# A change to a kernel

A Trainium2 kernel in raw Bass. Each change is traced through the code before it is run; then its result is given, and at the end why.

## The inputs

From the reference program:

~~~python
D_MODEL = 1024
BATCH = 1
SEQ = 1024
DEPTH = 2
N_HEADS_A = 8
HEAD_DIM_A = 64
ROT_DIM = HEAD_DIM_A // 4
ROPE_THETA = 500000.0
DILATED_BRANCHES = ((128, 1), (512, 4), (2048, 16))
N_HEADS_B = 4
DV_B = 128
DK_B = DV_B // 2
GATE_RANK = 16
GATE_TAU = 16.0
GLA_CHUNK = 64
D_SGU = D_MODEL
N_GROUPS_C = 8
GROUP_C = D_SGU // N_GROUPS_C
SGU_CHUNK = 128
D_FF = 2816
CONV_W = 3
A_WIDTH = N_HEADS_A * HEAD_DIM_A
B_QK = N_HEADS_B * DK_B
B_V = N_HEADS_B * DV_B
AB_SPLITS = (A_WIDTH, A_WIDTH, A_WIDTH, B_QK, B_QK, B_V, B_V, GATE_RANK)
W_IN_AB = 3 * A_WIDTH + 2 * B_QK + 2 * B_V + GATE_RANK
NEG = -1e30
EPS = 1e-6
kernel_name = 'hybrid_dilated_gla_sgu_convffn'
_drawn_inputs = setup_inputs
def setup_inputs(seed: int = 0) -> dict:
    key = jax.random.key(seed)
    ks = jax.random.split(key, 24)
    f32 = jnp.float32
    n_even = (DEPTH + 1) // 2
    n_odd = DEPTH // 2
    out_scale = (2 * DEPTH) ** -0.5
    def normal(k, shape, scale):
        return jax.random.normal(k, shape, f32) * scale
    def gain(k, shape):
        return 1.0 + 0.02 * jax.random.normal(k, shape, f32)
    x = normal(ks[0], (BATCH, SEQ, D_MODEL), 1.0)
    positions = (jnp.arange(SEQ, dtype=jnp.int32)[None, :]
                 + jax.random.randint(ks[1], (BATCH, 1), 0, 4096, dtype=jnp.int32))
    return {
        'x': x,
        'positions': positions,
        'norm_mix': gain(ks[2], (DEPTH, D_MODEL)),
        'norm_ffn': gain(ks[3], (DEPTH, D_MODEL)),
        'w_in_ab': normal(ks[4], (n_even, D_MODEL, W_IN_AB), D_MODEL ** -0.5),
        'w_gate_up': normal(ks[5], (n_even, GATE_RANK, B_QK), GATE_RANK ** -0.5),
        'b_gate_up': normal(ks[6], (n_even, B_QK), 0.1),
        'g_out_b': gain(ks[7], (n_even, DV_B)),
        'w_out_ab': normal(ks[8], (n_even, D_MODEL, D_MODEL), D_MODEL ** -0.5 * out_scale),
        'w_in_c': normal(ks[9], (n_odd, D_MODEL, 2 * D_SGU), D_MODEL ** -0.5),
        'g_sgu': gain(ks[10], (n_odd, D_SGU)),
        'w_spatial': normal(ks[11], (n_odd, N_GROUPS_C, SGU_CHUNK, SGU_CHUNK), SGU_CHUNK ** -0.5),
        'b_spatial': 1.0 + normal(ks[12], (n_odd, N_GROUPS_C, SGU_CHUNK), 0.05),
        'w_out_c': normal(ks[13], (n_odd, D_SGU, D_MODEL), D_SGU ** -0.5 * out_scale),
        'w_up': normal(ks[14], (DEPTH, D_MODEL, 2 * D_FF), D_MODEL ** -0.5),
        'conv_w': normal(ks[15], (DEPTH, CONV_W, 2 * D_FF), CONV_W ** -0.5),
        'conv_b': normal(ks[16], (DEPTH, 2 * D_FF), 0.01),
        'w_down': normal(ks[17], (DEPTH, D_FF, D_MODEL), D_FF ** -0.5 * out_scale),
        'norm_final': gain(ks[18], (D_MODEL,)),
    }
def setup_inputs(seed=0):
    import zlib
    import numpy as np
    out = dict(_drawn_inputs(seed))
    spreads = {}
    factors = {'norm_mix': 4.26,
     'norm_ffn': 5.096,
     'b_gate_up': 5.397,
     'g_out_b': 8.0,
     'g_sgu': 8.0,
     'b_spatial': 3.925,
     'conv_b': 8.0,
     'norm_final': 2.896}
    for name, (base, spread) in spreads.items():
        noise = np.random.default_rng([zlib.crc32(name.encode()), seed]).standard_normal(out[name].shape)
        drawn = base * np.exp(spread * noise) if base else spread * noise
        out[name] = jnp.asarray(drawn.astype(out[name].dtype))
    for name, factor in factors.items():
        out[name] = (out[name] * factor).astype(out[name].dtype)
    return out
~~~

## The kernel

This version passes the check below. Parts that the changes do not touch are left out, as marked.

~~~python
from collections import namedtuple
from contextlib import ExitStack
import numpy as np
import concourse.bass as bass
from concourse import mybir
F32 = mybir.dt.float32
F32R = mybir.dt.float32r
I32 = mybir.dt.int32
U32 = mybir.dt.uint32
ALU = mybir.AluOpType
ACT = mybir.ActivationFunctionType
P = 128
D = 1024
S = 1024
# ... lines 15 to 20 left out
NCH = S // CH
# ... lines 22 to 25 left out
EPS = 1e-6
# ... lines 27 to 63 left out
def build(nc, xT, pos, consts, logmul, gains, wgu, bgu, wgl, w_in, w_out, w_u, w_v, w_outc, wsT, bsp,
          w_up, w_dn, conv, outT):
    with ExitStack() as ctx:
# ... lines 67 to 117 left out
        b_k = [sb("b_k0", 88, [P, S]), sb("b_k1", scr[0], [P, S])]
        b_q = [sb("b_q0", 92, [P, S]), sb("b_q1", scr[1], [P, S])]
        b_cum, b_e = sb("b_cum", scr[2], [P, S]), sb("b_e", scr[3], [P, S])
# ... lines 121 to 125 left out
        b_st = sb("b_st", 144, [P, NCH, P])
        b_att = sb("b_att", 172, [P, S])
        b_v = sb("b_v", 180, [P, S])
# ... lines 129 to 178 left out
        class Bsem:
            def __init__(self):
                self.ready = sem("b_result_ready")
                self.free = sem("b_result_taken")
# ... lines 183 to 185 left out
                self.min = sem("b_min")
# ... lines 187 to 189 left out
                self.state = sem("b_state")
                self.zero = sem("b_scores_zeroed")
                self.osq = [sem("b_out0_squared"), sem("b_out1_squared")]
                self.oe = [sem("b_out0_ln_exp"), sem("b_out1_ln_exp")]
                self.o = [sem("b_out0_steps"), sem("b_out1_steps")]
        B = Bsem()
        class Asem:
            def __init__(self):
                self.half = sem("a_first_half_projected")
                self.vt = sem("a_v_transposed")
                self.free = sem("a_proj_taken")
# ... lines 201 to 268 left out
        class Csem:
            def __init__(self):
# ... lines 271 to 279 left out
                self.ready = sem("c_result_ready")
                self.free = sem("c_result_taken")
# ... lines 282 to 413 left out
        def _(pool):
            def split(parity, loaded, slot, done, *free):
                pool.wait_ge(s_wdma[parity], loaded)
                for s_free, count in free:
# ... lines 418 to 423 left out
            def plain(n, slot, *free):
                split(n % 2, 16 * (n // 2 + 1), slot, n + 2, *free)
            def looped(n0, i, per, slot, *free):
                split(n0 % 2, i * (8 * per) + 16 * (n0 // 2 + 1), slot, i * per + (n0 + 2), *free)
# ... lines 428 to 439 left out
            def ffn(F, layer, res, norm):
# ... lines 441 to 451 left out
                for p in range(1, FT):
# ... lines 453 to 474 left out
                    pool.tensor_tensor(sums[:, 1, :], a21, a22, ALU.add).then_inc(F.sum.sem, 1)
# ... lines 476 to 486 left out
                    pool.wait_ge(*past(F.draw[n % 4], 16 * (n // 4 + 1)))
                    if n < 8:
                        pool.wait_ge(*past(F.prod, products(FT - 1, (P2, P5, P3, P4)[n // 2])))
                    else:
                        pool.wait_ge(*past(F.dk, n - 7))
                    pool.tensor_tensor(down_weight(w_hi, n), down_raw(n), ones[:, 0:1].to_broadcast([P, HALF]), ALU.mult
                                       ).then_inc(F.dhi.sem, 1)
                    pool.wait_ge(*past(F.dhi, n + 1))
                    pool.tensor_tensor(down_weight(w_lo, n), down_raw(n), down_weight(w_hi, n).bitcast(F32),
                                       ALU.subtract).then_inc(F.dlo.sem, 1)
            ffn(f0, 0, R_F0, norms[1])
            for t in range(4):
                plain(N_V + t, SLOT[t], past(f0.dk, DOWN - 6 + 2 * t))
            for t in range(4):
                plain(N_V + 4 + t, SLOT[t], (C.slot, t + 1) if t < 3 else (s_proj, R_V + ST))
            for m in range(KT):
                plain(N_CU + m, CU_SLOT[m % 2], (C.slot, 4 + m) if m < 2 else (s_proj, R_CU + m - 1))
            plain(N_WOC, WOC_SLOT[0], (C.slot, 6))
            plain(N_WOC + 1, WOC_SLOT[1], (s_proj, R_CU))
            with pool.Fori(0, (KT - 2) // 2) as i:
                for t in range(2):
                    looped(N_WOC + 2 + t, i, 2, WOC_SLOT[t], (s_proj, i * 2 + (R_WOC + t + 1)))
            ffn(f1, 1, R_F1, norms[3])
        def kv_col(c):
# ... lines 511 to 519 stand in the diff
        PROJECTED = ("k", "q", "v", "r")
        def b_index(kind, bp, a=0):
            return [r[:3] for r in B_SEQ].index((kind, bp, a))
        def b_out(kind, bp, a=0):
            slot = B_SEQ[b_index(kind, bp, a)][3]
            return ps[:, 2 * slot:2 * slot + 2, :].rearrange("p b n -> p (b n)")
        def b_count(kind, bp, a=0):
            n = b_index(kind, bp, a)
            projected = sum(r[0] in PROJECTED for r in B_SEQ[:n + 1])
            return (s_proj, projected) if kind in PROJECTED else (B.ready, n + 1 - projected)
        def b_taken(n):
            kind, bp, a, _ = B_SEQ[n]
            if kind == "kv":
                return B.state, 31 * bp + min(8 * (a + 1) + 1, 31)
            return B.free, sum(r[0] != "kv" for r in B_SEQ[:n + 1])
        def out_guess(bp, h):
            return b_kd if h == 0 else (b_qe, glT)[bp]
        UNITS = 16 * NHP
        V0, V1, T0, T1, K0, Q0, K1, Q1 = range(8)
        def unit(U):
            return U // 16, U % 16 // 2, U % 2
        def groups(qt):
            return range(0, qt + 1, 4)
        def groups_before(U):
            return sum(len(groups(unit(v)[1])) for v in range(U))
        PIECES = ((5, 5, 4, 4, 4, 4, 3, 3, 3, 3, 2, 2, 2, 2, 2, 2),) * 2 + (
                  (4, 4, 4, 4, 3, 3, 3, 3, 2, 2, 2, 2, 2, 2, 1, 1), (2, 2, 2, 2) + (0,) * 12)
        WO_START = 7
        def pieces_of(U):
            hp, u = U // 16, U % 16
            target, first = (hp + 1, 0) if hp < NHP - 1 else (hp, 50 - sum(PIECES[hp]))
            first += sum(PIECES[hp][:u])
            return [(target, first + j) for j in range(PIECES[hp][u])]
        def parts_of(U):
            last = (7, 15, 16, 17, 25, 33, 41, 49)
            return [(target, last.index(j)) for target, j in pieces_of(U) if j in last]
        WO_ORDER = (4, 5, 6, 7, 0, 1, 2, 3)
        @block.tensor
        def _(pe):
            def cross(out_of, act_hi_k, act_lo_k, wh, wl, k, first, last):
                out = out_of
                ins = None
                for h in range(2):
# ... lines 563 to 594 left out
            def b_project(kind, bp, a=0):
                slot_free(kind, bp, a)
                tile = N_B + 6 * bp + {"k": 0, "q": 1, "v": 2, "r": 4}[kind] + a
                project(b_out(kind, bp, a), tile % 2, tile + 1)
            def gate(bp):
                slot_free("g", bp)
                pe.wait_ge(B.glt, 1)
                pe.wait_ge(s_tab, 16 * 6)
                for st in range(ST):
                    ins = pe.matmul(b_out("g", bp)[:, st * P:(st + 1) * P], glT[0:17, st * P:(st + 1) * P],
                                    wgu_sb[0:17, bp * P:(bp + 1) * P], start=True, stop=True)
                ins.then_inc(B.ready, 1)
            def cumulate(bp):
                slot_free("cum", bp)
                pe.wait_ge(B.la, bp + 1)
                for st in range(ST):
                    ins = pe.matmul(b_out("cum", bp)[:, st * P:(st + 1) * P], b_la[:, st, :], cst[:, C_U:C_U + P],
                                    start=True, stop=True)
                ins.then_inc(B.ready, 1)
            def kd_transposes(bp):
                slot_free("kd", bp)
                pe.wait_ge(B.dec, 6 * bp + 2)
                for st in range(ST):
                    ins = pe.transpose(b_out("kd", bp)[:, st * P:(st + 1) * P], b_kd[:, st * P:(st + 1) * P], ident)
                ins.then_inc(B.ready, 1)
            def bv_transposes(bp, h):
                slot_free("vt", bp, h)
                pe.wait_ge(*b_taken(b_index("v", bp, h)))
                for st in range(ST):
                    ins = pe.transpose(b_out("vt", bp, h)[:, st * P:(st + 1) * P], b_vt[:, h, st * P:(st + 1) * P], ident)
                ins.then_inc(B.ready, 1)
            def chunk_kv(bp, g):
                slot_free("kv", bp, g)
                pe.wait_ge(*b_taken(b_index("vt", bp, 1)))
                for c in range(4 if g < 3 else 3):
                    n = 4 * g + c
                    rows = slice(CH * (n % 2), CH * (n % 2) + CH)
                    col = kv_col(c)
                    ins = pe.matmul(b_out("kv", bp, g)[:, col:col + 256], b_kdn[rows, n // 2, :], b_vn[rows, n // 2, :],
                                    start=True, stop=True)
                ins.then_inc(B.ready, 1)
            def chunk_scores(bp):
                slot_free("att", bp, 0)
                slot_free("att", bp, 1)
                pe.wait_ge(B.dec, 6 * bp + 6)
                for st in range(ST):
                    cols = slice(st * P, (st + 1) * P)
                    for h in range(2):
                        rows = slice(64 * h, 64 * h + 64)
                        ins = pe.matmul(b_out("att", bp, h)[:, cols], b_k[bp][rows, cols], b_q[bp][rows, cols],
                                        start=True, stop=True)
                        if st == ST - 1:
                            ins.then_inc(B.ready, 1)
            def chunk_out(bp):
                slot_free("o", bp, 0)
                slot_free("o", bp, 1)
                pe.wait_ge(B.state, 31 * bp + 31)
                pe.wait_ge(*b_taken(b_index("att", bp, 1)))
                for st in range(ST):
# ... lines 654 to 657 left out
                    for n in (2 * st, 2 * st + 1):
                        for h in range(2):
                            rows = slice(64 * h, 64 * h + 64)
                            ins = pe.matmul(b_out("o", bp, h)[:, n * CH:(n + 1) * CH], b_st[rows, n, :],
                                            b_qe[rows, n * CH:(n + 1) * CH], start=False, stop=True, skip_group_check=True)
                            if n == NCH - 1:
                                ins.then_inc(B.ready, 1)
            def out_squares(bp, h):
                slot_free("ss", bp, h)
                pe.wait_ge(B.osq[h], bp + 1)
                t = b_v if h == 0 else b_att
                for c in range(2):
                    ins = pe.matmul(b_out("ss", bp, h)[:, c * HALF:(c + 1) * HALF], ones[:], t[:, c * HALF:(c + 1) * HALF],
                                    start=True, stop=True)
                ins.then_inc(B.ready, 1)
            pe.wait_ge(s_wgl, 1)
            for k in range(KT + 1):
                if k < KT:
                    pe.wait_ge(*past(norms[0].lo, k + 1))
                    ins = cross(ps[0:16, 2:4, :].rearrange("p b n -> p (b n)"), act_hi[:, k, :], act_lo[:, k, :],
                                wgl_hi[:, k, :], wgl_lo[:, k, :], k, k == 0, k == KT - 1)
                    if k == KT - 1:
                        ins.then_inc(B.gl, 1)
                if k == 1:
                    pe.wait_ge(s_wsplit, N_B + 1)
                if k >= 1:
                    wcols = slice((k - 1) * P, k * P)
                    ins = cross(b_out("k", 0), act_hi[:, k - 1, :], act_lo[:, k - 1, :], w_hi[:, 0, wcols],
                                w_lo[:, 0, wcols], k - 1, k == 1, k == KT)
            ins.then_inc(s_proj, 1)
            pe.wait_ge(s_setup, 1)
            sum_squares(norms[0], slot2(2))
            b_project("q", 0)
            pe.wait_ge(*past(norms[0].var, 1))
            b_project("v", 0, 0)
            gate(0)
            b_project("v", 0, 1)
            cumulate(0)
            b_project("r", 0, 0)
            kd_transposes(0)
# ... lines 698 to 712 stand in the diff
            b_project("r", 1, 0)
            kd_transposes(1)
            bv_transposes(1, 0)
            bv_transposes(1, 1)
            b_project("r", 1, 1)
            def half_tile(hp, t, h, bank, k):
                n = N_A + 3 * hp + t
                if k == 0:
                    pe.wait_ge(s_wsplit, n + 1)
                out, cols, wcols = ps[:, bank, :], slice(h * HALF, (h + 1) * HALF), slice(k * P, (k + 1) * P)
                pe.matmul(out, w_hi[:, n % 2, wcols], act_hi[:, k, cols], start=(k == 0), stop=False)
                pe.matmul(out, w_hi[:, n % 2, wcols], act_lo[:, k, cols], start=False, stop=False)
                ins = pe.matmul(out, w_lo[:, n % 2, wcols], act_hi[:, k, cols], start=False, stop=(k == KT - 1))
                if k == KT - 1:
                    ins.then_inc(A.half if h == 0 else s_proj, 1)
            def v_transposes(hp, h):
                pe.wait_ge(A.free, 6 * hp + 1 + h)
                for st in range(4 * h, 4 * h + 4):
                    ins = pe.transpose(ps[:, h, (st % 4) * P:(st % 4 + 1) * P], a_vt[:, st * P:(st + 1) * P], ident)
                ins.then_inc(A.vt, 1)
            def piece(hp, j):
                if j < 16:
                    part, k = j // 8, j % 8
                elif j < 18:
                    part, k = T0 + j - 16, 0
                else:
                    part, k = K0 + (j - 18) // 8, (j - 18) % 8
                if part == V0 or part == V1:
                    if k == 0 and hp:
                        pe.wait_ge(A.free, 6 * hp - 1 + part)
# ... lines 743 to 749 left out
                else:
                    if k == 0:
                        pe.wait_ge(A.free, 6 * hp + 3 + part - K1)
# ... lines 753 to 811 left out
            for g in range(3):
                chunk_kv(1, g)
            pe.wait_ge(*b_taken(b_index("kd", 1)))
            for j in range(8):
                piece(0, j)
            chunk_kv(1, 3)
# ... lines 818 to 858 left out
            def residual(O, base, first):
                for m in range(first, KT):
                    if m >= 4:
                        pe.wait_ge(O.added, m - 3)
                    elif O is WOC:
                        pe.wait_ge(C.free, 13 + m)
# ... lines 865 to 1026 left out
            def c_u(r, m):
                if r >= 4:
                    pe.wait_ge(C.free, r - 3)
# ... lines 1030 to 1036 left out
            for g in range(KT):
                r = 2 + g
                if r >= 4:
                    pe.wait_ge(C.free, r - 3)
                for n in range(ST):
                    ins = pe.matmul(slot2(r)[:, n * P:(n + 1) * P], vs[:, g, n, :], wst[:, g, :], start=True, stop=True)
                ins.then_inc(C.ready, 1)
# ... lines 1044 to 1048 left out
        def _(dve):
            def carry_wait(j):
                dve.memset(carry[:, j:j + 1], 0.0)
            def norm_var(norm, psum):
                dve.wait_ge(*past(norm.sum, 1))
                dve.tensor_scalar(sq[:, 0, :], psum, 1.0 / D, EPS, ALU.mult, ALU.add).then_inc(norm.var.sem, 1)
            def norm_refine(norm):
# ... lines 1056 to 1061 left out
                dve.scalar_tensor_tensor(rstd[:], v, 1.5, rstd[:], ALU.add, ALU.mult).then_inc(norm.rstd.sem, 1)
            def accumulate(norm, k):
# ... lines 1064 to 1068 left out
                dve.tensor_tensor(acc[:], acc[:], sq[:, k % 2, :], ALU.add).then_inc(norm.acc.sem, 1)
# ... lines 1070 to 1090 left out
            def angles():
# ... lines 1092 to 1094 left out
                step(dve.tensor_scalar(r_n[:], r_a[:], 1.0 / TWO_PI, MAGIC, ALU.mult, ALU.add))
                step(dve.tensor_scalar(r_n[:], r_n[:], -MAGIC, None, ALU.add))
            def reduce_angles():
                for part in PI_PARTS:
                    step(dve.scalar_tensor_tensor(r_a[:], r_n[:], -part, r_a[:], ALU.mult, ALU.add))
                step(dve.tensor_scalar(r_a[:], r_a[:], 3.1415925, -3.1415925, ALU.min, ALU.max))
            def rope_tables():
                dve.wait_ge(s_rope_a, 2)
                step(dve.scalar_tensor_tensor(ropeC[:], r_r[:], -2.0, r_r[:], ALU.mult, ALU.mult))
                step(dve.scalar_tensor_tensor(ropeC[:], ropeC[:], 1.0, rstd[:], ALU.add, ALU.mult))
                step(dve.scalar_tensor_tensor(ropeS[:], ropeS[:], cst[:, C_SGN:C_SGN + 1], rstd[:], ALU.mult, ALU.mult))
            def ready(kind, bp, a=0):
                dve.wait_ge(*b_count(kind, bp, a))
                return b_out(kind, bp, a)
            def chunks(t):
                return t.rearrange("p (n c) -> p n c", c=CH)
            def at(t, c):
                return chunks(t)[:, :, c:c + 1].to_broadcast([P, NCH, CH])
            def take_kq(kind, bp):
                out = (b_k if kind == "k" else b_q)[bp]
                dve.tensor_tensor(out[:], ready(kind, bp), rstd[:], ALU.mult).then_inc(B.free, 1)
            def take_bv(bp, h):
                if bp:
                    dve.wait_ge(*b_count("vt", bp - 1, 1))
                dve.tensor_tensor(b_vt[:, h, :], ready("v", bp, h), rstd[:], ALU.mult).then_inc(B.free, 1)
            def log_sigmoid(bp):
                g = ready("g", bp)
                dve.tensor_scalar(b_cum[:], g, 0.0, None, ALU.min).then_inc(B.min, 1)
                dve.wait_ge(B.min, bp + 1)
                dve.scalar_tensor_tensor(b_e[:], b_cum[:], 2.0, g, ALU.mult, ALU.subtract).then_inc(B.free, 1)
            def log_decay(bp):
                dve.wait_ge(B.e, 6 * bp + 2)
                dve.tensor_tensor(b_la[:].rearrange("p a b -> p (a b)"), b_cum[:], b_e[:], ALU.subtract).then_inc(B.la, 1)
            def decays(bp):
                dve.tensor_copy(b_cum[:], ready("cum", bp)).then_inc(B.free, 1)
                dve.wait_ge(*b_taken(b_index("cum", bp)))
                dve.tensor_tensor(chunks(b_e[:]), at(b_cum[:], CH - 1), chunks(b_cum[:]), ALU.subtract).then_inc(B.dec, 1)
                dve.wait_ge(B.e, 6 * bp + 3)
                dve.tensor_tensor(b_kd[:], b_k[bp][:], b_e[:], ALU.mult).then_inc(B.dec, 1)
                dve.wait_ge(B.dec, 6 * bp + 2)
# ... lines 1135 to 1140 stand in the diff
                dve.tensor_tensor(oT[:, 4 + 2 * bp + h, :], ready("r", bp, h), rstd[:], ALU.mult).then_inc(B.free, 1)
            def take_by_position(bp):
                dve.tensor_copy(b_kdn[:].rearrange("p a b -> p (a b)"), ready("kd", bp)).then_inc(B.free, 1)
                for h in range(2):
                    dve.tensor_copy(b_vn[:, :, h * P:(h + 1) * P], ready("vt", bp, h).rearrange("p (a b) -> p a b", b=P)
                                    ).then_inc(B.free, 1)
            def scan(bp, g):
                if g == 0:
                    dve.memset(b_st[:, 0, :], 0.0).then_inc(B.state, 1)
# ... lines 1150 to 1158 stand in the diff
            def zero_scores(bp):
                dve.wait_ge(B.state, 31 * bp + 31)
                dve.memset(b_att[:], 0.0).then_inc(B.zero, 1)
                dve.memset(b_cum[:], 0.0).then_inc(B.zero, 1)
                dve.wait_ge(B.zero, 2 * bp + 2)
            def mask_scores(bp, h):
                out, att = ready("att", bp, h), b_att if h == 0 else b_cum
                for c in range(ST):
                    ins = dve.copy_predicated(att[:, c * P:(c + 1) * P], cst[:, C_M64:C_M64 + P].bitcast(U32),
                                              out[:, c * P:(c + 1) * P])
                ins.then_inc(B.free, 1)
            def take_bo(bp, h):
                dve.tensor_copy((b_k if h == 0 else b_q)[bp][:], ready("o", bp, h)).then_inc(B.free, 1)
            def out_var(bp, h):
                v = b_e if h == 0 else b_v
                dve.tensor_scalar(v[:], ready("ss", bp, h), 1.0 / P, EPS, ALU.mult, ALU.add).then_inc(B.free, 1)
            def out_step(bp, h, step):
                v, y, o = b_e if h == 0 else b_v, out_guess(bp, h), (b_k if h == 0 else b_q)[bp]
                c0 = 5 * bp
                if step == 0:
                    dve.wait_ge(B.oe[h], 2 * bp + 2)
                    dve.scalar_tensor_tensor(v[:], v[:], -0.5, y[:], ALU.mult, ALU.mult).then_inc(B.o[h], 1)
                    return
                dve.wait_ge(B.o[h], c0 + step)
                if step == 1:
                    dve.tensor_tensor(v[:], v[:], y[:], ALU.mult).then_inc(B.o[h], 1)
                elif step == 2:
                    dve.scalar_tensor_tensor(y[:], v[:], 1.5, y[:], ALU.add, ALU.mult).then_inc(B.o[h], 1)
                elif step == 3:
                    dve.wait_ge(B.osq[h], bp + 1)
                    dve.scalar_tensor_tensor(o[:], o[:], gain[:, G_OUT:G_OUT + 1], y[:], ALU.mult, ALU.mult).then_inc(B.o[h], 1)
                else:
                    dve.wait_ge(B.silu, 2 * bp + h + 1)
                    r = oT[:, 4 + 2 * bp + h, :]
                    dve.tensor_tensor(r, o[:], r, ALU.mult).then_inc(B.o[h], 1)
            take_kq("k", 0)
            take_kq("q", 0)
            take_bv(0, 0)
            log_sigmoid(0)
# ... lines 1198 to 1230 stand in the diff
                cols = slice(h * HALF, (h + 1) * HALF)
                if h == 0:
                    dve.wait_ge(A.half, 3 * hp + 1)
                    if hp:
                        dve.wait_ge(A.vn, 2 * hp)
                else:
                    dve.wait_ge(s_proj, R_A + 3 * hp + 1)
                dve.tensor_tensor(a_vt[:, cols], ps[:, h, :], rstd[:, cols], ALU.mult).then_inc(A.free, 1)
            def rope(hp, is_q, h, stage):
                cols, n = slice(h * HALF, (h + 1) * HALF), 4 * hp + 2 * h + is_q
                psum = ps[:, is_q, :]
                hi, lo = ((a_qh[hp % 2], a_ql[hp % 2]) if is_q else (a_kh[hp % 2], a_kl[hp]))
                sh, out = a_sh[hp > 0][:, 0:HALF], a_sh[hp > 0][:, HALF:S]
                if stage == 0:
                    if h == 0:
                        dve.wait_ge(A.half, 3 * hp + 2 + is_q)
                    else:
                        dve.wait_ge(s_proj, R_A + 3 * hp + 2 + is_q)
                    if n:
                        dve.wait_ge(A.rope, 5 * n)
                    dve.stream_shuffle(sh, psum, [(j + 8) % 16 if j < 16 else j for j in range(32)]).then_inc(A.rope, 1)
                    dve.tensor_tensor(out, psum, ropeC[:, cols], ALU.mult).then_inc(A.free, 1)
                    dve.wait_ge(A.rope, 5 * n + 1)
                    dve.tensor_tensor(sh, sh, ropeS[:, cols], ALU.mult).then_inc(A.rope, 1)
                    return
                dve.wait_ge(A.free, 6 * hp + 3 + 2 * h + is_q)
                dve.wait_ge(A.rope, 5 * n + 2)
                dve.tensor_tensor(out, out, sh, ALU.add).then_inc(A.rope, 1)
# ... lines 1259 to 1262 left out
            def top(U):
# ... lines 1264 to 1269 left out
                dve.tensor_tensor_reduce(a_s[:, U % 3, 0:keys], slot2(1 + U % 2)[:, 0:keys], lmul[:, S - keys:S],
                                         -A_SCALE, 1e30, ALU.add, ALU.min, tiny[:, 8 + U % 4:9 + U % 4]).then_inc(A.max, 1)
# ... lines 1272 to 1297 left out
            for g in range(3):
                scan(1, g)
            take_part(0, V0)
            scan(1, 3)
# ... lines 1302 to 1315 left out
            for U in range(UNITS):
# ... lines 1317 to 1321 left out
                if U < 5:
                    for n in (2 * U, 2 * U + 1):
                        out_step(1, 1 - n // 5, n % 5)
# ... lines 1325 to 1337 left out
            def residual(O, res, norm, F, layer):
# ... lines 1339 to 1360 left out
                for m in range(KT):
# ... lines 1362 to 1364 left out
                    dve.tensor_tensor(x[:, m, :], x[:, m, :], slot2(m), ALU.add).then_inc(O.added, 1)
# ... lines 1366 to 1384 left out
            def ffn(F, layer, norm, nxt, last):
# ... lines 1386 to 1388 left out
                def taps(p, t):
# ... lines 1390 to 1392 left out
                    dve.scalar_tensor_tensor(fc[:, 1:S], fz[:, t, 0:S - 1], cw[:, layer, tile, 1:2], fc[:, 1:S],
                                             ALU.mult, ALU.add).then_inc(F.tap.sem, 1)
                    dve.wait_ge(*past(F.tap, 2 * tile + 1))
                    dve.scalar_tensor_tensor(fc[:, 2:S], fz[:, t, 0:S - 2], cw[:, layer, tile, 0:1], fc[:, 2:S],
                                             ALU.mult, ALU.add).then_inc(F.tap.sem, 1)
                def gate(p):
                    dve.wait_ge(*past(F.tap, 4 * p + 4))
                    dve.wait_ge(*past(F.silu, p + 1))
                    if p >= 2:
                        dve.wait_ge(*past(F.kept[p % 2], 16 * (p // 2)))
                    elif p == 0:
                        for m in range(4, 6):
                            dve.wait_ge(s_x[m], 48 + 32 * layer)
                    dve.tensor_tensor(gst[:, p % 2, :], fs[:], slot2(3), ALU.mult).then_inc(F.gated.sem, 1)
# ... lines 1407 to 1412 left out
                def pair(p):
                    dve.wait_ge(*past(F.prod, products(p, P2)))
                    dve.wait_ge(*past(F.snap, 3 * p - 2))
                    dve.tensor_tensor(fz[:, 0, 0:HALF], ps[:, 3, :], snap[:, 0, :], ALU.add).then_inc(F.ev.sem, 1)
                    gate(p - 1)
# ... lines 1418 to 1421 left out
                    dve.tensor_tensor(fz[:, 1, HALF:S], ps[:, p % 2, :], snap[:, 2, :], ALU.add).then_inc(F.ev.sem, 1)
# ... lines 1423 to 1427 left out
                    dve.tensor_tensor(fz[:, 0, HALF:S], ps[:, 2, :], snap[:, 1, :], ALU.add).then_inc(F.ev.sem, 1)
# ... lines 1429 to 1436 left out
                def add(m):
# ... lines 1438 to 1441 left out
                    dve.tensor_tensor(x[:, m, :], x[:, m, :], slot2(m), ALU.add).then_inc(F.xadd.sem, 1)
# ... lines 1443 to 1449 left out
                gate(FT - 1)
                for n in range(3, DOWN):
                    g_low(n)
                    if n == FT + 4:
                        for m in range(4):
                            add(m)
# ... lines 1456 to 1461 left out
                for m in range(4, KT):
                    add(m)
# ... lines 1464 to 1475 left out
            dve.tensor_tensor(v8, sums[:, 0:8], sums[:, 8:16], ALU.add).then_inc(C.t, 1)
            dve.wait_ge(C.t, 1)
            dve.tensor_scalar(v8, v8, 1.0 / D, EPS, ALU.mult, ALU.add).then_inc(C.t, 1)
# ... lines 1479 to 1483 left out
            dve.scalar_tensor_tensor(y8, t8, 1.5, y8, ALU.add, ALU.mult).then_inc(C.t, 1)
# ... lines 1485 to 1487 left out
            def c_scale(r, m):
# ... lines 1489 to 1491 left out
                dve.tensor_tensor(cz[:, m % 2, :], slot2(r), rstd[:], ALU.mult).then_inc(C.free, 1)
# ... lines 1493 to 1498 left out
            for g in range(KT):
                r = 2 + g
                dve.wait_ge(C.ready, g + 1)
                dve.scalar_tensor_tensor(vs[:, g, :, :], slot2(r).rearrange("p (a b) -> p a b", b=P),
                                         gain[:, G_SGU + g:G_SGU + g + 1],
                                         bspb[:, None, g * P:(g + 1) * P].to_broadcast([P, ST, P]),
                                         ALU.mult, ALU.add).then_inc(C.free, 1)
            dve.wait_ge(C.free, 10)
# ... lines 1507 to 1518 left out
            def last_add(h, m):
                cols = LAST[h]
                dve.wait_ge(*past(f1.dres, 3 + 4 * h + m - 3))
                dve.tensor_tensor(x[:, m, cols], x[:, m, cols], slot2(m)[:, cols], ALU.add).then_inc(L[h].added, 1)
            def last_accumulate(h, m):
# ... lines 1524 to 1526 left out
                dve.tensor_tensor(acc[:, cols], acc[:, cols], sq[:, m % 2, cols], ALU.add).then_inc(L[h].acc, 1)
            def last_var(h):
                dve.wait_ge(L[h].sum, 1)
                dve.tensor_scalar(sq[:, 0, LAST[h]], ps[:, h, :], 1.0 / D, EPS, ALU.mult, ALU.add).then_inc(L[h].step, 1)
            def last_refine(h):
# ... lines 1532 to 1537 left out
                dve.scalar_tensor_tensor(y, v, 1.5, y, ALU.add, ALU.mult).then_inc(L[h].step, 1)
# ... lines 1539 to 1553 left out
                        last_scale(0, range(3))
                    elif h and m == 6:
                        last_scale(0, range(3, 5))
                last_accumulate(h, KT - 1)
            last_var(1)
            last_scale(0, range(5, KT))
            last_refine(1)
            last_scale(1, range(KT))
        @block.scalar
        def _(act):
            def guess(norm):
                act.wait_ge(*past(norm.var, 1))
                act.activation(rstd[:], sq[:, 0, :], ACT.Ln).then_inc(norm.ln.sem, 1)
                act.wait_ge(*past(norm.ln, 1))
                act.activation(rstd[:], rstd[:], ACT.Exp, scale=-0.5).then_inc(norm.exp.sem, 1)
            def high(norm, k):
                act.activation(act_hi[:, k, :], x[:, k, :], ACT.Copy, scale=gain[:, norm.col + k:norm.col + k + 1]
                               ).then_inc(norm.hi.sem, 1)
            def square(norm, k):
                if k >= 3:
                    act.wait_ge(*past(norm.acc, k - 2))
                act.activation(sq[:, k % 2, :] if k else acc[:], x[:, k, :], ACT.Square).then_inc(norm.sq.sem, 1)
            act.wait_ge(s_cst, 16)
            for k in range(KT):
                act.wait_ge(s_x[k], 16)
                high(norms[0], k)
                square(norms[0], k)
            guess(norms[0])
            def b_exps(bp):
                act.wait_ge(*b_taken(b_index("g", bp)))
                act.activation(b_e[:], b_e[:], ACT.Exp).then_inc(B.e, 1)
                act.wait_ge(B.e, 6 * bp + 1)
                act.activation(b_e[:], b_e[:], ACT.Ln, bias=1.0).then_inc(B.e, 1)
                act.wait_ge(B.dec, 6 * bp + 1)
                act.activation(b_e[:], b_e[:], ACT.Exp).then_inc(B.e, 1)
                act.wait_ge(B.dec, 6 * bp + 3)
                act.activation(b_v[:], b_e[:], ACT.Exp).then_inc(B.e, 1)
                act.wait_ge(B.e, 6 * bp + 4)
                act.activation(b_e[:], b_e[:], ACT.Exp, scale=-1.0).then_inc(B.e, 1)
                act.activation(b_cum[:], b_cum[:], ACT.Exp).then_inc(B.e, 1)
            def b_silu(bp, h):
                act.wait_ge(*b_taken(b_index("r", bp, h)))
                r = oT[:, 4 + 2 * bp + h, :]
                act.activation(r, r, ACT.Silu).then_inc(B.silu, 1)
            def b_square(bp, h):
                act.wait_ge(*b_taken(b_index("o", bp, h)))
                act.activation((b_v if h == 0 else b_att)[:], (b_k if h == 0 else b_q)[bp][:], ACT.Square
                               ).then_inc(B.osq[h], 1)
            def b_guess(bp, h):
                act.wait_ge(*b_taken(b_index("ss", bp, h)))
                y = out_guess(bp, h)
                act.activation(y[:], (b_e if h == 0 else b_v)[:], ACT.Ln).then_inc(B.oe[h], 1)
                act.wait_ge(B.oe[h], 2 * bp + 1)
                act.activation(y[:], y[:], ACT.Exp, scale=-0.5).then_inc(B.oe[h], 1)
            b_exps(0)
            b_silu(0, 0)
            b_silu(0, 1)
            b_square(0, 0)
            b_square(0, 1)
            act.wait_ge(s_rope_v, 10)
            act.activation(ropeS[:], r_a[:], ACT.Sin).then_inc(s_rope_a, 1)
            act.activation(r_r[:], r_a[:], ACT.Sin, scale=0.5).then_inc(s_rope_a, 1)
            b_guess(0, 0)
            b_guess(0, 1)
            b_exps(1)
            b_silu(1, 0)
            b_silu(1, 1)
            def take_vn(hp, h):
                act.wait_ge(A.vt, 2 * hp + h + 1)
                if hp >= 2:
                    act.wait_ge(A.pv, 16 * (hp - 1))
                act.activation(a_vn[hp % 2][:, 4 * h:4 * h + 4, :].rearrange("p a b -> p (a b)"), ps[:, h, :], ACT.Copy
                               ).then_inc(A.vn, 1)
            def exp(U):
                keys = (unit(U)[1] + 1) * P
                act.wait_ge(A.max, U + 1)
                if U >= 4:
                    act.wait_ge(A.rl, U - 3)
                act.activation(a_s[:, U % 3, 0:keys], a_s[:, U % 3, 0:keys], ACT.Exp, scale=-1.0,
                               bias=tiny[:, 8 + U % 4:9 + U % 4], accum_out=tiny[:, 12 + U % 4:13 + U % 4]
                               ).then_inc(A.e, 1)
            def take(U, gi):
                n = min(4, unit(U)[1] + 1 - 4 * gi)
                act.wait_ge(A.pt, groups_before(U) + gi + 1)
                if U >= 2:
                    act.wait_ge(A.pv, U - 1)
                act.activation(a_pt[:, U % 2, 4 * gi * P:(4 * gi + n) * P], ps[:, 6, 0:n * P], ACT.Copy).then_inc(A.ptf, 1)
            def split_high(O, k):
                src = oT[:, k, :] if O is WO else vs[:, k, :, :].rearrange("p a b -> p (a b)")
                act.activation(act_hi[:, k, :], src, ACT.Copy).then_inc(O.hi, 1)
            take_vn(0, 0)
            take_vn(0, 1)
            b_square(1, 0)
            b_square(1, 1)
            exp(0)
            b_guess(1, 1)
            exp(1)
            b_guess(1, 0)
            for U in range(UNITS):
                hp, u = U // 16, U % 16
                for gi in range(len(groups(unit(U)[1]))):
                    take(U, gi)
                if U + 2 < UNITS:
                    exp(U + 2)
                for target, part in parts_of(U):
                    if part == T0 or part == T1:
                        take_vn(target, part - T0)
                kk = U - 16 * (NHP - 1) - WO_START + 2
                if 0 <= kk < KT - 1:
                    if kk == 0:
                        act.wait_ge(s_proj, R_WO)
                        act.wait_ge(B.o[0], 10)
                        act.wait_ge(B.o[1], 10)
                    if WO_ORDER[kk] == NHP - 2:
                        act.wait_ge(A.of, 8 * (NHP - 1))
                    split_high(WO, WO_ORDER[kk])
            act.wait_ge(A.of, UNITS // 2)
            split_high(WO, NHP - 1)
            for k in range(KT):
                act.dma_start(x[:, k, :], xT[k]).then_inc(s_x[k], 16)
            def residual(O, res, norm, F, layer):
                def gain_x(out, j, k):
                    act.wait_ge(*past(F.tadd, 4 * j))
                    act.activation(out[:], x[:, k, :], ACT.Copy, scale=gain[:, norm.col + k:norm.col + k + 1]
                                   ).then_inc(F.xg.sem, 1)
# ... lines 1679 to 1813 left out
            act.activation(tiny[:, 52:60], tiny[:, 44:52], ACT.Ln).then_inc(C.ta, 1)
            act.wait_ge(C.ta, 1)
            act.activation(tiny[:, 52:60], tiny[:, 52:60], ACT.Exp, scale=-0.5).then_inc(C.ta, 1)
            for m in range(KT - 1):
                act.wait_ge(C.free, m + 1 if m < 2 else 8 + m + 1)
# ... lines 1819 to 1823 left out
            act.wait_ge(C.free, 8 + KT)
# ... lines 1825 to 1830 left out
            def last_guess(h):
                y = rstd[:, LAST[h]]
                act.wait_ge(L[h].step, 1)
                act.activation(y, sq[:, 0, LAST[h]], ACT.Ln).then_inc(L[h].guess, 1)
# ... lines 1835 to 1894 left out
~~~

## The check

Each version is built for the chip and then run in the instruction-level simulator with its race detector on. The run must end, and the outputs must be finite and agree with the reference within bounds. A version can fail by a data race, a semaphore race, a deadlock, NaN or inf, wrong values, a read of memory that it has not written, or a refusal by the build. The simulator fills memory that was never written with NaN and refuses most reads of bytes that still belong to an earlier tile. The race detector takes semaphore waits and drains, with what follows from them, as order. Queue order serves between TensorE's matmuls and transposes, except in the row-tile case below; on another engine it does not order a compute instruction's write after an earlier compute instruction's read, whatever the distance. It also counts as data races, when nothing orders them, two engines on one PSUM bank and 32-partition quadrant, reads included; two matmuls from different row tiles of one tiling mode into one bank and quadrant; and two Pool instructions in which different Q7 cores both read or both write the same 16 partitions, the cores being counted from each operand's start partition. A wait on an engine's compute instruction covers its earlier compute instructions. Most reads of SBUF or PSUM bytes last written under another tensor's name are refused, padding included.

## Change 1, to the kernel above

~~~diff
--- before.py
+++ after.py
@@ -511,9 +511,9 @@
             return (c % 2) * HALF + (c // 2) * 256
         B_SEQ = (("k", 0, 0, 0), ("q", 0, 0, 3), ("v", 0, 0, 2), ("g", 0, 0, 1), ("v", 0, 1, 0), ("cum", 0, 0, 3),
                  ("r", 0, 0, 2), ("kd", 0, 0, 1), ("vt", 0, 0, 0), ("vt", 0, 1, 3), ("r", 0, 1, 2),
-                 ("kv", 0, 0, 1), ("kv", 0, 1, 0), ("kv", 0, 2, 3), ("kv", 0, 3, 2), ("att", 0, 0, 1), ("att", 0, 1, 0),
-                 ("k", 1, 0, 3), ("o", 0, 0, 2), ("o", 0, 1, 1), ("q", 1, 0, 0), ("ss", 0, 0, 3), ("ss", 0, 1, 2),
-                 ("v", 1, 0, 1), ("g", 1, 0, 0), ("v", 1, 1, 3), ("cum", 1, 0, 2), ("r", 1, 0, 1), ("kd", 1, 0, 0),
+                 ("kv", 0, 0, 1), ("kv", 0, 1, 0), ("kv", 0, 2, 3), ("k", 1, 0, 2), ("kv", 0, 3, 1), ("att", 0, 0, 0),
+                 ("att", 0, 1, 3), ("q", 1, 0, 1), ("o", 0, 0, 2), ("o", 0, 1, 0), ("v", 1, 0, 1), ("ss", 0, 0, 3),
+                 ("ss", 0, 1, 2), ("g", 1, 0, 0), ("v", 1, 1, 3), ("cum", 1, 0, 2), ("r", 1, 0, 1), ("kd", 1, 0, 0),
                  ("vt", 1, 0, 3), ("vt", 1, 1, 2), ("r", 1, 1, 1),
                  ("kv", 1, 0, 3), ("kv", 1, 1, 2), ("kv", 1, 2, 1), ("kv", 1, 3, 3), ("att", 1, 0, 2), ("att", 1, 1, 1),
                  ("o", 1, 0, 3), ("o", 1, 1, 2), ("ss", 1, 0, 1), ("ss", 1, 1, 3))
@@ -698,15 +698,16 @@
             bv_transposes(0, 0)
             bv_transposes(0, 1)
             b_project("r", 0, 1)
-            for g in range(4):
+            for g in range(3):
                 chunk_kv(0, g)
+            b_project("k", 1)
+            chunk_kv(0, 3)
             chunk_scores(0)
-            b_project("k", 1)
+            b_project("q", 1)
             chunk_out(0)
-            b_project("q", 1)
+            b_project("v", 1, 0)
             out_squares(0, 0)
             out_squares(0, 1)
-            b_project("v", 1, 0)
             gate(1)
             b_project("v", 1, 1)
             cumulate(1)
@@ -1135,6 +1136,7 @@
                 dve.tensor_tensor(chunks(b_e[:]), chunks(b_cum[:]), at(b_cum[:], CH // 2 - 1), ALU.subtract).then_inc(B.dec, 1)
                 dve.wait_ge(B.e, 6 * bp + 6)
                 dve.scalar_tensor_tensor(b_qe[:], b_q[bp][:], A_SCALE, b_cum[:], ALU.mult, ALU.mult).then_inc(B.dec, 1)
+                take_gate(bp, 0)
                 dve.scalar_tensor_tensor(b_q[bp][:], b_q[bp][:], A_SCALE, b_v[:], ALU.mult, ALU.mult).then_inc(B.dec, 1)
                 dve.tensor_tensor(b_k[bp][:], b_k[bp][:], b_e[:], ALU.mult).then_inc(B.dec, 1)
             def take_gate(bp, h):
@@ -1150,9 +1152,9 @@
                 kv = ready("kv", bp, g)
                 for c in range(4 if g < 3 else 3):
                     n = 4 * g + c
-                    dve.wait_ge(B.state, 31 * bp + 2 * n + 1)
                     for h in range(2):
                         rows = slice(64 * h, 64 * h + 64)
+                        dve.wait_ge(B.state, 31 * bp + (2 * n + h if n else 1))
                         dve.scalar_tensor_tensor(
                             b_st[rows, n + 1, :], b_st[rows, n, :], b_cum[rows, n * CH + CH - 1:(n + 1) * CH],
                             kv[rows, kv_col(c) + h * P:kv_col(c) + (h + 1) * P], ALU.mult, ALU.add).then_inc(B.state, 1)
@@ -1198,33 +1200,33 @@
             log_decay(0)
             take_bv(0, 1)
             decays(0)
-            take_gate(0, 0)
             take_by_position(0)
             take_gate(0, 1)
-            for g in range(4):
+            for g in range(3):
                 scan(0, g)
+            take_kq("k", 1)
+            scan(0, 3)
             zero_scores(0)
             mask_scores(0, 0)
             mask_scores(0, 1)
             angles()
-            take_kq("k", 1)
+            take_kq("q", 1)
             take_bo(0, 0)
             take_bo(0, 1)
             reduce_angles()
-            take_kq("q", 1)
+            take_bv(1, 0)
             out_var(0, 0)
             out_var(0, 1)
-            for step_n in range(5):
+            log_sigmoid(1)
+            for step_n in range(4):
                 out_step(0, 0, step_n)
-            rope_tables()
-            take_bv(1, 0)
-            log_sigmoid(1)
+            log_decay(1)
+            out_step(0, 0, 4)
             for step_n in range(5):
                 out_step(0, 1, step_n)
-            log_decay(1)
+            rope_tables()
             take_bv(1, 1)
             decays(1)
-            take_gate(1, 0)
             take_by_position(1)
             take_gate(1, 1)
             def take_v(hp, h):
~~~

### Trace

1. Diff, hunk by hunk.
   - `B_SEQ`: k1 moves to index 14 on slot 2, kv3 to index 15 on slot 1, att0/att1 to slots 0 and 3, q1 to index 18 on slot 1, o1 to slot 0, and v(1,0) to index 21, before the two ss. It touches PSUM slots 0–3 and the counts of `s_proj`, `B.ready`, `B.free`.
   - PE: three `chunk_kv`, then k1, kv3, scores, q1, out, v(1,0), squares, gate(1).
   - `decays`: `take_gate(bp, 0)` moves inside it, between the `b_qe` and `b_q` products.
   - `scan`: the wait on `B.state` moves into the head loop, with count `2n+h`, or 1 at n=0.
   - DVE main order: k1 before `scan(0, 3)`; q1 before `take_bo`; `take_bv(1, 0)` before the `out_var` pair; `log_sigmoid(1)` before `out_step(0, 0, ...)`; `log_decay(1)` after step 3 of head 0; `rope_tables` last of these. It touches `b_e`, `b_cum`, `b_v`, `b_k[1]`, `b_q[1]`.

2. Does PE order match `B_SEQ`? From index 11 the list reads kv0, kv1, kv2, k1, kv3, att0, att1, q1, o0, o1, v10, ss0, ss1, g1, v11, cum1, r10, kd1, vt, vt, r11. The PE calls come in that order. Projected tiles stay k1, q1, v10, v11, r10, r11, so tile numbers `N_B + 6` to `N_B + 11` rise in issue order and the `s_proj` counts agree.

3. Does DVE increment `B.free` in list order? After r01 come k1, att0, att1, q1, o0, o1, v10, ss0, ss1, g1, v11, cum1, r10, kd1, vt, vt, r11. Inside `decays`, cum comes first and r(bp,0) next, ahead of kd in `take_by_position`. The kv entries are excluded by `sum(r[0] != "kv" ...)`. The counts agree.

4. Slots, by previous user in the list: k1 on 2 follows r01; kv3 on 1 follows kv0 (state 9); att0 on 0 follows kv1 (17); att1 on 3 follows kv2 (25); q1 on 1 follows kv3 (31); o0 on 2 follows k1; o1 on 0 follows att0; v10 on 1 follows q1; ss0 on 3 follows att1; ss1 on 2 follows o0; g1 on 0 follows o1. Each previous user is taken by DVE ahead of the point where DVE needs the new result, so no cycle appears. The body of `slot_free` is left out; its use here is read from its calls.

5. `take_gate` inside `decays`: it waits for r(bp,0), which PE issues right after `cumulate` and before `kd_transposes`, so it depends on nothing later in `decays`. It increments `B.free`, not `B.dec`, so k is still the sixth `B.dec` and `chunk_scores` waits `6 * bp + 6` rightly. The function is defined later in the same scope, but before the first call.

6. `scan` counts. The memset gives 1; chunk n, head h gives number 2n+2+h. Chunk 0 waits 1 for both heads. Chunk 1, head 0 waits 2, the write of chunk 0 head 0; head 1 waits 3. Chunk 7, head 1 waits 15, which is chunk 6 head 1 (12+2+1). Chunk 14, head 1 waits 29, which is chunk 13 head 1 (26+3). Each head waits for exactly its own predecessor, so the read of `b_st[rows, n, :]` is ordered.

7. Is `b_cum` free at `log_sigmoid(1)`? `chunk_out(0)` follows `mask_scores(0, 1)`, which put the scores in `b_cum`. DVE took o0 and o1 through `ready("o", ...)`, so the matmuls reading it have completed. That write is ordered.

8. Is `b_e` free at `log_sigmoid(1)`? `out_var` has `v = b_e if h == 0 else b_v`, so `out_var(0, 0)` stores the head 0 variance in `b_e`. ACT then runs `b_guess(0, 0)`: it waits `b_taken` of ss0 and executes `act.activation(y[:], (b_e if h == 0 else b_v)[:], ACT.Ln)`. Next, `out_step(0, 0, 0)` waits `B.oe[0]` at 2 and reads `v[:]`, again `b_e`. In the old order `log_sigmoid(1)` followed all five of those steps.

9. Now DVE runs `out_var(0, 0)`, `out_var(0, 1)`, `log_sigmoid(1)`. The last executes `dve.scalar_tensor_tensor(b_e[:], b_cum[:], 2.0, g, ALU.mult, ALU.subtract)`. Its waits are the ready count of g1 and `B.min` at 2. Does either imply that the ACT Ln has read `b_e`? `B.min` is raised by DVE itself. g1 comes from `gate(1)`, which waits for the slot (o1 taken), `B.glt`, `s_tab`, and PE order behind `out_squares`. `out_squares` waits `B.osq[h]`, raised by `b_square`, which ACT issues before the two `ACT.Sin` and `b_guess`. Nothing there waits on `B.oe[0]`.

10. So the DVE write of `b_e` and the ACT read of `b_e` in `b_guess(0, 0)` have no order: a write against a read of the same [128, 1024] buffer on two engines. The Trainium skill's overview says engines run in parallel and synchronize only through semaphores, and no such semaphore stands here.

11. More follows. `out_step(0, 0, 0)` would scale a value derived from g1 rather than the variance, in place. `b_exps(1)` waits for g1 taken, which is raised by `log_sigmoid(1)`, and runs Exp and Ln in place on `b_e` while DVE steps 0 to 2 read and write it. `log_decay(1)` waits `B.e` at 8, which ACT reaches after both guesses, so nothing hangs. Values would also be wrong, but the unordered accesses come first.

12. Remaining places. `take_bv(1, 0)` writes `b_vt[:, 0, :]` behind `b_count("vt", 0, 1)`, which covers the transposes. Head 1 keeps `b_v` until its five steps end, and `decays(1)` with its `b_v` Exp comes after them. `rope_tables` still waits `s_rope_a` at 2 and now merely runs later. The early writes of `b_k[1]` and `b_q[1]` use `scr[0]` and `scr[1]`; whether other names share those bytes is decided in lines left out.

13. Weighing: list order, counts and the `scan` waits hold. The `b_e` reuse is unordered on every schedule of the printed code, and the detector meets it before any final comparison of wrong values. The forecast is a data race between `log_sigmoid(1)` on DVE and `b_guess(0, 0)` on ACT.

Verdict before the run: it fails with a data race (chance of passing: 4 in 100).

### Result

The version failed with a data race.

~~~text
RaceCondition: Single-core race (core 0)
WRITE(b_e_99) without proper synchronization with prior op READ(b_e_99) which is Activation instruction #31, but this WRITE is only synchronized with Activation instructions through #28.
Prior Instruction I-17352 : ACT Activation wait:S[b_result_taken]>=19 out=[dt.float32@b_kd_100_set:[[1024, 128], [1, 1024]]] in=[dt.float32@b_e_99_set:[[1024, 128], [1, 1024]], 0, 1, 0] func=ActivationFunctionType.Ln  update:S[b_out0_ln_exp]++1
Current Instruction I-14370 : DVE TensorScalarPtr wait:S[b_min]>=2 out=[dt.float32@b_e_99_set:[[1024, 128], [1, 1024]]] in=[dt.float32@b_cum_98_set:[[1024, 128], [1, 1024]], 2, dt.float32@ps_set:[[4096, 128], [1, 1024]]] op0=AluOpType.mult reverse0=False op1=AluOpType.subtract reverse1=False apply_transpose=False is_tensor_scalar_addr=False is_scalar_tensor_tensor=True is_tensor_tensor_scan=False negate_second_output=False  update:S[b_result_taken]++1
~~~

## Trying a fix

Steps 8 to 10 of the trace found this fault. The message's READ of `b_e`, Activation #31, is the Ln of `b_guess(0, 0)`; I-14370 is the second instruction of `log_sigmoid(1)`. Its `b_min` wait of 2 leaves it behind Activation #28 only. The write must follow `out_step(0, 0, 2)`, the last reader of that variance.

~~~diff
--- before.py
+++ after.py
@@ -1218,7 +1218,8 @@
             out_var(0, 0)
             out_var(0, 1)
+            for step_n in range(3):
+                out_step(0, 0, step_n)
             log_sigmoid(1)
-            for step_n in range(4):
-                out_step(0, 0, step_n)
+            out_step(0, 0, 3)
             log_decay(1)
             out_step(0, 0, 4)
~~~

Step 0 waits for `B.oe[0]` at 2, past the Ln, and `B.min` at 2 then covers the reads of `b_e` in steps 0 to 2. Steps 3 and 4 never touch `b_e`. No count or order of `B.free` changes, and the first Exp and the Ln of `b_exps(1)` still precede `log_decay(1)`. The remaining risk is that `b_la`, now written before `rope_tables`, shares bytes in left-out lines with a rope buffer. That seems unlikely. Chance of passing: 86 in 100.

The patched version passed the check.

The run confirms that three steps before `log_sigmoid(1)` cure the fault, with no wait added (the patched version was not run on a chip). The pass shows no conflict over `b_la`, which the forecast called unlikely to share bytes, a guess at left-out lines. "Must follow" holds while the variance stays in `b_e`. The patch gives up the gate's overlap with steps 0 to 2.

## Why change 1 failed

The rule comes from the check's race detector, and the Trainium skill's overview agrees: engines are ordered only by semaphores. A buffer that another engine still has to read needs such an order before it is written again. Before change 1, `dve.wait_ge(B.oe[h], 2 * bp + 2)` in `out_step(0, 0, 0)` stood before that write. A chip would be harmed (not run): by program order `out_step(0, 0, 0)` reads `b_e` after the variance is overwritten.

The trace in hindsight. The forecast was right, by the right cause. Steps 8 to 10 decided it, and they hold: the variance in `b_e`, the missing wait on `B.oe[0]`, and the unordered pair.

The further effects of step 11, the wrong variance and `b_exps(1)` against the head 0 steps, were not run to a result. The patched version lacks them, since `log_sigmoid(1)` now follows the last use of that variance. Step 4 rested on the left-out `slot_free` body, and step 12 left the bytes of `scr[0]` and `scr[1]` open. The failing run stopped at the race and settled neither. The patched version keeps both parts of the change and passed, so under the check neither holds a fault.

To carry over. When a producer is moved earlier on one engine, list every scratch buffer it writes and find the wait that proves the other engine has finished reading the old contents. The wait may have stood in a step that the move jumped over, as `B.oe` did in `out_step`. List the reads that the producer's own engine still has to make of the old contents too: here a wait on `B.oe[0]` alone would order the Ln, but steps 0 to 2 would still find the variance overwritten.
